# A change to a kernel

A Trainium2 kernel in raw Bass. Each change is traced through the code before it is run; then its result is given, and at the end why.

## The inputs

From the reference program:

~~~python
D_MODEL = 1024
BATCH = 1
SEQ = 512
DEPTH = 2
GRID_W = 64
CTX_LEN = 256
EPS = 1e-6
NEG_INF = -1e30
NA_HEADS = 8
NA_HEAD_DIM = 64
NA_WIDTH = NA_HEADS * NA_HEAD_DIM
NA_KH = 8
NA_KW = 16
SGU_GROUPS = 8
SGU_WIDTH = D_MODEL - NA_WIDTH
SGU_GROUP_DIM = SGU_WIDTH // SGU_GROUPS
SGU_CHUNK = 128
HYB_IN = 3 * NA_WIDTH + 2 * SGU_WIDTH
RET_HEADS = 8
RET_QK_DIM = D_MODEL // RET_HEADS
RET_V_DIM = 2 * RET_QK_DIM
RET_QK_WIDTH = RET_HEADS * RET_QK_DIM
RET_V_WIDTH = RET_HEADS * RET_V_DIM
RET_CHUNK = 128
RET_IN = 2 * RET_QK_WIDTH + 2 * RET_V_WIDTH
ROPE_BASE = 10000.0
D_FF = 2816
CONV_W = 3
N_EVEN = (DEPTH + 1) // 2
N_ODD = DEPTH // 2
DEPTH_2 = 1
N_ATTN_HEADS = 8
ATTN_DH = 64
ATTN_DV = 2 * ATTN_DH
ATTN_QK_DIM = N_ATTN_HEADS * 2 * ATTN_DH
ATTN_V_DIM = N_ATTN_HEADS * ATTN_DV
ATTN_SCALE = ATTN_DH ** -0.5
ATTN_QBLOCK = 128
ROPE_THETA = 10000.0
ROPE_AXIS_DIM = ATTN_DH // 2
D_SSD = D_MODEL
SSD_HEADDIM = 64
SSD_HEADS = D_SSD // SSD_HEADDIM
SSD_GROUPS = 4
def setup_inputs(seed=0):
    out = dict(first_inputs(seed))
    for name, value in second_inputs(seed + 1).items():
        if name != "x":
            out[name + "_2"] = value
    return out
def setup_inputs(seed=0):
    import zlib
    import numpy as np
    out = dict(_drawn_inputs(seed))
    spreads = {}
    factors = {'na_rpb': 5.572,
     'g_post_mix_2': 2.786,
     'g_post_ffn_2': 4.614,
     'g_attn_subln_2': 3.767,
     'conv_b_2': 4.01,
     'd_skip_2': 4.199,
     'g_ssd_norm_2': 2.773}
    for name, (base, spread) in spreads.items():
        noise = np.random.default_rng([zlib.crc32(name.encode()), seed]).standard_normal(out[name].shape)
        drawn = base * np.exp(spread * noise) if base else spread * noise
        out[name] = jnp.asarray(drawn.astype(out[name].dtype))
    for name, factor in factors.items():
        out[name] = (out[name] * factor).astype(out[name].dtype)
    return out
~~~

## The kernel

This version passes the check below. Parts that the changes do not touch are left out, as marked.

~~~python
from contextlib import ExitStack
import numpy as np
import concourse.bass as bass
from concourse import mybir
F32 = mybir.dt.float32
I32 = mybir.dt.int32
U32 = mybir.dt.uint32
ALU = mybir.AluOpType
ACT = mybir.ActivationFunctionType
AX = mybir.AxisListType
P = 128
D = 1024
# ... lines 13 to 372 left out
class Linear(Stage):
    def __init__(self, k, w, n_tiles, rhs, dst, kt=KD, spans=(LAT, CTX), func=ACT.Copy, t0=0, d0=0, scale=1.0, norm=None):
        self.norm = norm
        self.k, self.w, self.n_tiles, self.rhs, self.dst, self.kt = k, w, n_tiles, rhs, dst, kt
        self.spans, self.func, self.t0, self.d0, self.scale = spans, func, t0, d0, scale
        self.upt = -(-kt // 8)
# ... lines 379 to 383 left out
    def cols(self, j):
        return min(8, self.kt - 8 * (j % self.upt)) * P
# ... lines 386 to 394 left out
    def tensor(self, pe):
        k, upt = self.k, self.upt
        def unit(i, j):
# ... lines 398 to 401 left out
            ks = range(part * 8, min(part * 8 + 8, self.kt))
            if part == 0:
                pe.wait_ge(k.sig("out_taken").sem, self.taken + t - 1 + i * (self.body // upt))
            for s, (o, w) in enumerate(self.spans):
                for c in ks:
                    mm = pe.matmul(k.ps[:, 2 * s + t % 2, 0:w],
                                   lhsT=k.ring[:, u % SLOTS, (c % 8) * P:(c % 8 + 1) * P],
                                   rhs=self.rhs[:, c, o:o + w], start=c == 0, stop=c == self.kt - 1)
# ... lines 410 to 451 left out
class ModLinear(Stage):
    def __init__(self, k, w, rhs, sets, counts, dst, kt=KD, blocked=None, scale=1.0, func=ACT.Copy, spans=(LAT, CTX)):
        self.k, self.w, self.rhs, self.sets, self.kt = k, w, rhs, sets, kt
        self.dst, self.blocked, self.spans = dst, blocked, spans
        self.n = n = len(dst)
        self.scale = scale if isinstance(scale, tuple) else (scale,) * n
        self.func = func if isinstance(func, tuple) else (func,) * n
        self.upt = -(-kt // 8)
        assert len(counts) == n * self.upt and sum(counts) == 4 * len(sets)
        self.chunks = split([(i, c) for i in range(len(sets)) for c in range(4)], counts)
        self.turn_at = [None] * (n * self.upt)
        self.part_u, self.chunk_u, self.end = [], [], [0] * len(sets)
        for m, chunks in enumerate(self.chunks):
            self.part_u.append(k.units(1))
            self.chunk_u.append([k.units(4) for _ in chunks])
            for (i, c), u in zip(chunks, self.chunk_u[m]):
                if c == 3:
                    self.end[i] = u + 4
                    assert self.turn_at[m + 1] is None
                    self.turn_at[m + 1] = i
        k.sig("unit_used").take(n * self.upt + 16 * len(sets))
        self.taken = k.sig("out_taken").take(n)
    def sync(self, sp):
        k = self.k
        def load(u, src, c=UC):
            if u >= SLOTS:
                sp.wait_ge(k.sig("unit_used").sem, u - SLOTS + 1)
            sp.dma_start(k.ring[:, u % SLOTS, 0:c], src).then_inc(k.slot[u % SLOTS], 16)
        for m, chunks in enumerate(self.chunks):
            load(self.part_u[m], *weight_unit(self.w, self.kt, m // self.upt, m % self.upt))
            for (i, c), u in zip(chunks, self.chunk_u[m]):
                for j in range(4):
                    load(u + j, self.sets[i].unit(4 * c + j))
    def tensor(self, pe):
        k = self.k
        for m, chunks in enumerate(self.chunks):
            t, part, u = m // self.upt, m % self.upt, self.part_u[m]
            if part == 0:
                pe.wait_ge(k.sig("out_taken").sem, self.taken + t - 1)
            pe.wait_ge(k.slot[u % SLOTS], slot_count(u))
            for s, (o, w) in enumerate(self.spans):
                for c in range(8 * part, min(8 * part + 8, self.kt)):
                    mm = pe.matmul(k.ps[:, 2 * s + t % 2, 0:w], lhsT=k.ring[:, u % SLOTS, (c % 8) * P:(c % 8 + 1) * P],
                                   rhs=self.rhs[:, c, o:o + w], start=c == 0, stop=c == self.kt - 1)
            mm.then_inc(k.sig("unit_used").sem, 1)
            for (i, c), cu in zip(chunks, self.chunk_u[m]):
                self.sets[i].chunk(pe, c, cu)
            if self.turn_at[m] is not None:
                self.sets[self.turn_at[m]].turn(pe)
    def scalar(self, act):
        k = self.k
        for m, chunks in enumerate(self.chunks):
            t = m // self.upt
            if m % self.upt == self.upt - 1:
                act.wait_ge(k.sig("unit_used").sem, self.part_u[m] + 1)
                for s, (o, w) in reversed(list(enumerate(self.spans))):
                    out, src = self.dst[t][:, o:o + w], k.ps[:, 2 * s + t % 2, 0:w]
                    if self.blocked is not None and s == 0 and t < 8:
                        out = out.rearrange("p (b r c) -> p r b c", b=LTT, r=8)
                        src = src.rearrange("p (r b c) -> p r b c", r=8, b=LTT)
                    a = act.activation(out, src, self.func[t], scale=self.scale[t])
                a.then_inc(k.sig("out_taken").sem, 1)
            for i, c in chunks:
                if c == 3:
                    self.sets[i].take(act, self.end[i])
    def vector(self, dve):
        for i in self.turn_at:
            if i is not None:
                self.sets[i].finish(dve)
    def gpsimd(self, pool):
        if self.blocked is None:
            return
        for c in range(KD):
            pool.tensor_copy(self.blocked[:, c, :].rearrange("p (b r c) -> p b r c", b=LTT, r=8),
                             self.k.H[:, c, 0:T].rearrange("p (r b c) -> p b r c", r=8, b=LTT))
def weight_unit(w, kt, t, part):
    if kt == KD:
        return w[t], UC
    if kt == 2 * KD:
        return w[2 * t + part], UC
# ... lines 532 to 539 stand in the diff
        self.upt = -(-kt // 8)
        self.n_tail = KD - done
        np_ = len(parts)
        self.u0 = k.units(self.n_tail * self.upt)
        self.h0 = k.units(head.n)
        k.sig("unit_used").take(self.n_tail * self.upt + head.n)
        self.phases = [list(range(done, KD))] * np_ + [head.tiles(p) for p in range(np_)]
        self.first = [sum(len(x) for x in self.phases[:f]) for f in range(2 * np_ + 1)]
        self.acc = k.at(off, N)
        self.sq = k.at(off + N, 4, 256)
        self.xn = k.at(off + N + 1024, 2, KD, 256)
        self.sd = k.at(off + N + 5120, 2, 2, 256)
        self.rs = k.at(off + N + 6144, 2, 2, 256)
        self.tmp = k.at(off + N + 7168, N)
        s = k.sig
        self.rdy = s("part_ready").take(sum(not self.is_last(f, t) for f in range(2 * np_) for t in self.phases[f]))
        self.tak_a = s("part_taken").take(sum(not head.turned(f - np_, t) if f >= np_ else True
                                              for f in range(2 * np_) for t in self.phases[f]))
        self.tak_v = s("turned_part_taken").take(sum(f >= np_ and head.turned(f - np_, t)
                                                     for f in range(2 * np_) for t in self.phases[f]))
        self.early = s("early_summed").take(1)
        self.sqd = s("tail_squared").take(self.n_tail * np_)
        self.added = s("tail_added").take(self.n_tail * np_)
        self.sums = s("sum_ready").take(2 * np_)
        self.roots = s("root_ready").take(2 * np_)
        self.grown = s("tokens_added").take(KD * np_)
        self.squared = s("square_ready").take(KD * np_)
        self.summed = s("squares_added").take(np_)
        self.scaled = s("scaled_ready").take(2 * np_)
        self.normed = s("part_normed").take(KD * np_)
        self.left, self.made = self.counts()
    def is_last(self, f, t):
        np_ = len(self.parts)
        return f == np_ - 1 if f < np_ else f - np_ == self.head.last(t)
    def counts(self):
        left, made, a, v, r = [], [], self.tak_a, self.tak_v, self.rdy
        for f, tiles in enumerate(self.phases):
            tail = f < len(self.parts)
            for t in tiles:
                if not tail and self.head.turned(f - len(self.parts), t):
                    v += 1
                    left.append(("turned_part_taken", v))
                else:
                    a += 1
                    left.append(("part_taken", a))
                if self.is_last(f, t):
                    made.append(("unit_used", self.u0 + (t - self.done + 1) * self.upt if tail else self.h0 + t + 1))
                else:
                    r += 1
                    made.append(("part_ready", r))
        return left, made
    def sync(self, sp):
        k = self.k
        def load(u, src, c):
            if u >= SLOTS:
                sp.wait_ge(k.sig("unit_used").sem, u - SLOTS + 1)
            sp.dma_start(k.ring[:, u % SLOTS, 0:c], src).then_inc(k.slot[u % SLOTS], 16)
        for t in range(self.n_tail):
            for part in range(self.upt):
                load(self.u0 + t * self.upt + part, *weight_unit(self.w, self.kt, self.done + t, part))
        for t in range(self.head.n):
            load(self.h0 + t, self.head.w[t], UC)
    def tensor(self, pe):
        k, np_ = self.k, len(self.parts)
        def first_sum(c):
            o, w, _ = self.parts[c]
            pe.wait_ge(k.sig("tail_added").sem, self.added + self.n_tail * (c + 1))
            pe.matmul(k.ps[:, 6, 0:w], lhsT=k.c("ones"), rhs=self.acc[:, o:o + w], start=True, stop=True)\
                .then_inc(k.sig("sum_ready").sem, 1)
        def second_sum(c):
            pe.wait_ge(k.sig("squares_added").sem, self.summed + c + 1)
            pe.matmul(k.ps[:, 7, 0:256], lhsT=k.c("ones"), rhs=self.xn[:, c % 2, 0, :], start=True, stop=True)\
                .then_inc(k.sig("sum_ready").sem, 1)
        for f, tiles in enumerate(self.phases):
            tail = f < np_
            p = f % np_
            o, w, _ = self.parts[p]
            x, kt, upt, u0 = (self.rhs, self.kt, self.upt, self.u0) if tail else (k.H, KD, 1, self.h0)
            for i, t in enumerate(tiles):
                n = self.first[f] + i
                if n >= 4:
                    sem, count = self.left[n - 4]
                    pe.wait_ge(k.sig(sem).sem, count)
                for c in range(kt):
# ... lines 624 to 630 stand in the diff
                        pe.wait_ge(k.slot[u % SLOTS], slot_count(u))
                    if not tail and i == 0:
                        pe.wait_ge(k.sig("part_normed").sem, self.normed + KD * p + c + 1)
                    mm = pe.matmul(k.ps[:, n % 4, 0:w], lhsT=k.ring[:, u % SLOTS, (c % 8) * P:(c % 8 + 1) * P],
                                   rhs=x[:, c, o:o + w], start=c == 0, stop=c == kt - 1)
                    if self.is_last(f, t):
                        if c % 8 == 7 or c == kt - 1:
                            mm.then_inc(k.sig("unit_used").sem, 1)
                    elif c == kt - 1:
                        mm.then_inc(k.sig("part_ready").sem, 1)
    def scalar(self, act):
        k, np_ = self.k, len(self.parts)
        def root(c, j):
            o, w, _ = self.parts[c]
            act.wait_ge(k.sig("sum_ready").sem, self.sums + 2 * c + j + 1)
            act.activation(self.sd[:, c % 2, j, :], k.ps[:, 6 + j, 0:w], ACT.Sqrt, bias=EPS, scale=1.0 / D)\
                .then_inc(k.sig("root_ready").sem, 1)
        def squares(c):
            o, w, _ = self.parts[c]
            for j in range(KD):
                act.wait_ge(k.sig("tokens_added").sem, self.grown + KD * c + j + 1)
                act.activation(self.xn[:, c % 2, j, :], k.X[:, j, o:o + w], ACT.Square)\
                    .then_inc(k.sig("square_ready").sem, 1)
        def shift(c):
            o, w, kind = self.parts[c]
            layer, gain, at = self.pre
            for j in range(KD):
                if j % 4 == 0:
                    act.wait_ge(k.sig("scaled_ready").sem, self.scaled + 2 * c + j // 4 + 1)
                act.activation(k.H[:, j, o:o + w], self.xn[:, c % 2, j, :], ACT.Identity,
                               bias=k.mods[:, layer, kind, at, j:j + 1], scale=k.mods[:, layer, kind, gain, j:j + 1])\
                    .then_inc(k.sig("part_normed").sem, 1)
        for f, tiles in enumerate(self.phases):
            tail = f < np_
            o, w, _ = self.parts[f % np_]
            kt = self.kt if tail else KD
            for i in range(len(tiles) + 1):
                if 1 <= f <= np_:
                    now = lambda m: min(m // kt, len(tiles)) == i
                    if now(self.ROOT1):
                        root(f - 1, 0)
                    if now(self.SQUARES):
                        squares(f - 1)
                    if now(self.ROOT2):
                        root(f - 1, 1)
                    if now(self.SHIFT):
                        shift(f - 1)
                if i == len(tiles):
                    break
                n = self.first[f] + i
                src = k.ps[:, n % 4, 0:w]
                sem, count = self.made[n]
                act.wait_ge(k.sig(sem).sem, count)
                if not tail:
                    self.head.take(act, f - np_, tiles[i], src, o, w)
                    continue
                if n >= 4:
                    act.wait_ge(k.sig("tail_added").sem, self.added + n - 3)
                act.activation(self.sq[:, n % 4, :], src, ACT.Square).then_inc(k.sig("tail_squared").sem, 1)
                act.copy(self.Yo[:, tiles[i], o:o + w], src).then_inc(k.sig("part_taken").sem, 1)
    def gpsimd(self, pool):
        k = self.k
        self.head.gpsimd(pool)
        pool.wait_ge(k.sig("early_summed").sem, self.early + 1)
        n = 0
        for o, w, _ in self.parts:
            for i in range(self.n_tail):
                pool.wait_ge(k.sig("tail_squared").sem, self.sqd + n + 1)
                if i:
                    pool.wait_ge(k.sig("tail_added").sem, self.added + n)
                acc = self.acc[:, o:o + w]
                pool.tensor_tensor(acc, acc, self.sq[:, n % 4, :], ALU.add).then_inc(k.sig("tail_added").sem, 1)
                n += 1
    def vector(self, dve):
        k, np_ = self.k, len(self.parts)
        def own(a):
            a.then_inc(k.dve.count(), 1)
            dve.wait_ge(k.dve.sem, k.dve.value())
        hi = max(o + w for o, w, _ in self.parts)
        for t in range(self.done):
# ... lines 711 to 746 left out
        for f, tiles in enumerate(self.phases):
            kt = self.kt if f < np_ else KD
            for i in range(len(tiles) + 1):
                if 1 <= f <= np_:
                    now = lambda m: min(m // kt, len(tiles)) == i
                    if now(self.ROOT1):
                        grow(f - 1)
                    if now(self.ROOT2):
                        scale(f - 1)
                if f >= np_ and i < len(tiles) and self.head.turned(f - np_, tiles[i]):
                    o, w, _ = self.parts[f - np_]
                    self.head.apply(dve, f - np_, tiles[i], k.ps[:, (self.first[f] + i) % 4, 0:w], o, w)
# ... lines 759 to 1313 left out
class Retention(Stage):
    def __init__(self, k, decays, QK, V, O, head0, off):
# ... lines 1316 to 1324 left out
        self.kt, self.kw = s("keys_turned").take(4), s("keys_weighted").take(4)
# ... lines 1326 to 1402 left out
    def scalar(self, act):
        k, d = self.k, self.d
        def keys(h):
            act.wait_ge(k.sig("keys_turned").sem, self.kt + h + 1)
# ... lines 1407 to 1489 left out
    def __init__(self, k, view, groups, per, gain, off, when, after=1.0):
        self.k, self.view, self.per, self.gain, self.when, self.after = k, view, per, gain, when, after
# ... lines 1492 to 1931 left out
        self.k, self.sizes, self.tiles = k, sizes, tiles
# ... lines 1933 to 1962 left out
        self.k, self.g, self.Y, self.tiles = k, g, Y, tiles
# ... lines 1964 to 2762 left out
def plan(k, d, out):
# ... lines 2764 to 2770 left out
    tiles = lambda v: [v[:, t] for t in range(v.shape[1])]
# ... lines 2772 to 2783 left out
    add(ModLinear(k, d["ffn_out0"], hid, sets[1][1:3] + sets[2][0:1], (1, 1, 1, 0) * 4 + (0, 0), tiles(k.H)[0:6], kt=FT))
    QK = k.at(F + 8192, 8, N)
    add(Seam(k, d["ffn_out0"], hid, k.H, 6, (0, 5), (1, 1, 0), both,
             TurnedHead(k, d["ret_qk"], tiles(QK), 4, 3, Rope(k, d, 64, "cos_r", F + 25600, 16)), F + FT * N, kt=FT))
# ... lines 2788 to 2800 left out
    add(ModLinear(k, d["ret_out"], O, sets[2][1:3], (1,) * 8 + (0, 0),
                  tiles(Yo)[0:5], kt=16, spans=(LAT,)))
    raw = k.at(F + FT * N + 6 * N, 4, T)
    add(Seam(k, d["ret_out"], O, Yo, 5, (1, 2), (1, 4, 3), latent, Head(k, d["ffn_in1"], 4, 2, tiles(raw)),
             F + 12288, kt=16))
# ... lines 2806 to 2809 left out
    add(Linear(k, d["ffn_out1"], 6, hid, k.H, kt=FT, spans=(LAT,)))
    add(Seam(k, d["ffn_out1"], hid, k.H, 6, (1, 5), (2, 1, 0), latent,
             TurnedHead(k, d["dif_qk"], tiles(Q), 8, 2, Rope(k, d, 32, "cos_d", F + 25600, 16, scale=0.125)),
             F + FT * N, kt=FT))
# ... lines 2814 to 3006 left out
~~~

## The check

Each version is built for the chip and then run in the instruction-level simulator with its race detector on. The run must end, and the outputs must be finite and agree with the reference within bounds. A version can fail by a data race, a semaphore race, a deadlock, NaN or inf, wrong values, a read of memory that it has not written, or a refusal by the build. The simulator fills memory that was never written with NaN and refuses most reads of bytes that still belong to an earlier tile.

## Change 1, to the kernel above

~~~diff
--- before.py
+++ after.py
@@ -532,8 +532,8 @@
     c = min(8, kt - 8 * part) * P
     return w[t, :, part * UC:part * UC + c], c
 class Seam(Stage):
-    SUM1, SUM2 = 5, 27
-    ROOT1, SQUARES, ROOT2, SHIFT = 6, 17, 28, 34
+    SUM1, SUM2 = 5, 33
+    ROOT1, SQUARES, ROOT2, SHIFT = 6, 17, 34, 40
     def __init__(self, k, w, rhs, Yo, done, post, pre, parts, head, off, kt=KD):
         self.k, self.w, self.rhs, self.Yo, self.done, self.parts, self.head, self.kt = k, w, rhs, Yo, done, parts, head, kt
         self.post, self.pre = post, pre
@@ -624,7 +624,7 @@
                     m = i * kt + c
                     if 1 <= f <= np_ and m == self.SUM1:
                         first_sum(f - 1)
-                    if 1 <= f <= np_ and m == self.SUM2:
+                    if 1 <= f <= np_ and m == min(self.SUM2, len(tiles) * kt - 1):
                         second_sum(f - 1)
                     u = u0 + (t - self.done if tail else t) * upt + c // 8
                     if c % 8 == 0:
~~~

### Trace

1. The hunks.
 - Class constants: `SUM2` 27→33, `ROOT2` 28→34, `SHIFT` 34→40; `SUM1`, `ROOT1`, `SQUARES` stay. They move `second_sum` on TensorE (bank 7, `squares_added`, `sum_ready`), `root(.,1)` and `shift` on ScalarE (`root_ready`, `scaled_ready`, `part_normed`, `k.H`), and `scale` on VectorE.
 - `tensor`: the trigger becomes `m == min(self.SUM2, len(tiles) * kt - 1)`. No buffer, shape or count changes.

2. Does `second_sum` fire exactly once for each phase 1..np_? For `kt=FT`, 2816/128 = 22, with n_tail = 2: m runs 0..43, so min(33, 43) = 33, in tile 1 (c=11). For `kt=16`, n_tail = 3: m runs 0..47, so 33, in tile 2 (c=1). At f = np_ the head uses kt = 8. `Head.tiles` is left out, but the passing kernel needed m = 27 there, so at least 4 tiles are in that phase. With 4 tiles m runs 0..31 and the trigger is 31; with 8 tiles it is 33. Without the clip the 4-tile head would never fire. It fires once in each, after `SUM1` = 5, so `sum_ready` keeps its order.

3. ScalarE's `now(m)` uses `min(m // kt, len(tiles))`.
 - kt=22, 2 tiles: `ROOT2` 28//22 = 1 and 34//22 = 1; `SHIFT` 1 and 1. Nothing moves between tiles.
 - kt=16, 3 tiles: `SQUARES` 1, `ROOT2` 1→2, `SHIFT` 2→2.
 - head kt=8, 4 tiles: `SQUARES` 2, `ROOT2` 3→4, `SHIFT` 4→4.
 - head kt=8, 8 tiles: `ROOT2` 3→4, `SHIFT` 4→5.
 In a shared slot the code order remains root, squares, root, shift.

4. kt=16 middle trip: can `root(f-1,1)` at i=2 block TensorE? It waits `sum_ready` from m=33, inside tile 2. Tile 2's bank wait is `left[n - 4]`, a tile taken earlier by ScalarE: at f=1, n=5 waits on n=1. ScalarE has already performed that take. `squares` ran at i=1, before. TensorE reaches 33 without the root, so the cycle closes empty.

5. The four-tile head at f = np_ is the tight case. TensorE at m=31 waits `squares_added` before the final matmul of tile 3. ScalarE issues `squares(f-1)` at i=2, after takes of tiles 0 and 1, both complete on TensorE by m=15. ScalarE then waits for tile 3 before `root`, which is at i=4. Tile 3 needs `second_sum`, but `second_sum` does not need `root(.,1)`. No ScalarE/TensorE cycle appears.

6. Who increments `squares_added`? GpSimd's printed body increments only `tail_added`, and ScalarE's printed body only `square_ready`; the adder should be VectorE, in the omitted bodies of `grow` or `scale`. If it sat in `scale`, the 4-tile turned head would matter: `scale` moves from i=3 to i=4, behind `apply` of tile 3, whose product waits on m=31. That would be a cycle if tile 3 is turned in that phase. If it sits in `grow` (i=0), nothing is lost: the latest work `grow` waits for is ScalarE's i=2 work, which needs tiles 0 and 1 from TensorE. The deciding lines are left out; calls named for the two roots put the addition before the second root more naturally in `grow`. This remains open, not a finding.

7. Eight tiles: tile 4 at TensorE waits tile 0's taking, done before VectorE's i=4. m=33 then supplies the sum; root and `scale` run at i=4, `shift` at i=5 after tile 4. Tiles 5 to 7 wait for takings of tiles 1 to 3, which precede `scale`. Closed.

8. Do later `shift`s miss a reader or overtake one? Head phases wait `part_normed` at `self.normed + KD * p + c + 1`. Every shift for part f-1 still ends within phase f, and the last part's within f = np_, while its consumer is a later phase when np_ exceeds 1. `latent` and `both` cover 512 and 768 tokens in 256-wide parts, so np_ exceeds 1. Writes to `k.H` only come later, still behind `scaled_ready`.

9. Bank 7 and `xn`: the next `second_sum` waits `squares_added`, which needs squares issued on ScalarE after the previous `root(.,1)`. The Trainium skill gives ScalarE's queue as strict FIFO but warns that same-engine order is no data fence; here both are reads and writes of different memory, and the chain through `sum_ready`, `root_ready` and `scaled_ready` is unchanged. `xn` alternates by `c % 2`. Bank 7 is neither 0..3 nor 6, so interrupting tile 3's accumulation at c=7 clears no other group's bits.

10. Weighing: no printed line gives a fault. The riskiest access is `second_sum` at m=31 in a four-tile head; `SQUARES` at i=2 supplies its squares ahead of it. The remaining danger is a deadlock if the omitted `scale` makes `squares_added`. The forecast is a pass.

Verdict before the run: it passes the check (chance of passing: 77 in 100).

### Result

The version passed the check. It also gave the right result on a Trainium2 chip.

## Why change 1 passed

A near version deadlocked:

~~~text
DeadlockException: Deadlock detected!
simulate(): machine quiescent with 20 timeline(s) still parked — deadlock:
  core 0 I-12707: parked on SemWait { wait: SyncWait { sync_type: semaphore, id: 115, ant_name: Some("sum_ready"), wait_mode: sem_ge_imm, wait_value: Some(8), wait_reg: None }, receive_overhead_ns: 8 }
  core 0 I-15146: parked on SemWait { wait: SyncWait { sync_type: semaphore, id: 211, ant_name: Some("stage_met"), wait_mode: sem_ge_imm, wait_value: Some(36), wait_reg: None }, receive_overhead_ns: 8 }
[cut]
~~~

From that version to this one:

~~~diff
--- before.py
+++ after.py
@@ -625,5 +625,5 @@
                     if 1 <= f <= np_ and m == self.SUM1:
                         first_sum(f - 1)
-                    if 1 <= f <= np_ and m == self.SUM2:
+                    if 1 <= f <= np_ and m == min(self.SUM2, len(tiles) * kt - 1):
                         second_sum(f - 1)
                     u = u0 + (t - self.done if tail else t) * upt + c // 8
~~~

The riskiest place is the last tail-to-head boundary, f = np_, where TensorE runs head tiles with kt = 8. With four tiles m goes from 0 to 31, and `SUM2` is now 33. A plain `m == self.SUM2` is never true there, so `second_sum` is not issued and `sum_ready` stays short.

`m == min(self.SUM2, len(tiles) * kt - 1)` makes it m = 31, in tile 3. ScalarE's side was already capped: `min(m // kt, len(tiles)) == i` puts `ROOT2` (34 // 8 = 4) at i = 4, after the last take. The squares come at 17 // 8 = 2, ahead of it.

The near version differs only in that condition. Its message has a wait parked on `sum_ready` at 8; in the printed code that wait stands in `root`. The stage is not named; likely it is a root whose second sum was skipped in a four-tile head. The `stage_met` wait at 36 is likely a consequence. Before the change m = 27 fell inside four tiles, so no cap was needed.

The rule comes from the code: each trigger that feeds a counted wait must fire once within its phase. The message shows the result when one does not. This version passed in the simulator and gave the right result on the chip.

The trace in hindsight. The forecast was right, and step 2 decided it: "Without the clip the 4-tile head would never fire." Step 5 completes it by showing squares at i=2 ahead of m=31.

Step 6 has false words: "ScalarE's printed body only `square_ready`". That body also increments `root_ready`, `part_normed`, `tail_squared` and `part_taken`. It does not increment `squares_added`, so the argument survives.

Step 6 also guessed at the omitted `grow` and `scale`. The pass settles that the cycle it feared does not arise, not which function adds the squares. Step 8's part widths rest on left-out lines.

To carry over. When a loop-index trigger for a counted semaphore is moved later, compute the last index of the shortest phase, and check that the producer's trigger is capped to fire there just as the consumer's is.
